# A change to a kernel

A Trainium2 kernel in raw Bass. Each change is traced through the code before it is run; then its result is given, and at the end why.

## The inputs

From the reference program:

~~~python
D_MODEL = 1024
BATCH = 1
SEQ = 512
DEPTH = 2
N_A_LAYERS = DEPTH // 2
N_B_LAYERS = DEPTH - N_A_LAYERS
A_HEADS = 16
A_HEAD_DIM = D_MODEL // A_HEADS
A_QKV_WIDTH = 3 * A_HEADS * A_HEAD_DIM
Q_BLOCK = 128
B_GROUPS = ((128, 1), (512, 4), (2048, 16))
B_N_GROUPS = len(B_GROUPS)
B_HEADS_PER_GROUP = 8
B_HEAD_DIM = 64
B_WINDOW_STEPS = 128
B_Q_WIDTH = B_N_GROUPS * B_HEADS_PER_GROUP * B_HEAD_DIM
B_OUT_WIDTH = B_HEADS_PER_GROUP * B_HEAD_DIM
B_KV_WIDTH = 2 * B_Q_WIDTH
ALIBI_TOTAL_HEADS = B_N_GROUPS * B_HEADS_PER_GROUP
D_FF = 2816
CONV_WIDTH = 3
RMS_EPS = 1e-6
CHUNK = 64
N_EVEN = (DEPTH + 1) // 2
N_ODD = DEPTH // 2
EPS = 1e-6
ROPE_THETA = 10000.0
GM_GROUPS = 4
GM_GROUP_DIM = 128
GM_WIDTH = GM_GROUPS * GM_GROUP_DIM
GM_BLOCK = 128
MLA_HEADS = 8
MLA_Q_RANK = 384
MLA_KV_RANK = 256
MLA_NOPE = 64
MLA_ROPE = 32
MLA_V = 64
MLA_QK = MLA_NOPE + MLA_ROPE
ATTN_BLOCK = 128
EVEN_IN = 2 * GM_WIDTH + MLA_Q_RANK + MLA_KV_RANK + MLA_ROPE
RET_HEADS = 4
def setup_inputs(seed=0):
    out = dict(first_inputs(seed))
    for name, value in second_inputs(seed + 1).items():
        if name != "x":
            out[name + "_2"] = value
    return out
def setup_inputs(seed=0):
    import zlib
    import numpy as np
    out = dict(_drawn_inputs(seed))
    spreads = {}
    factors = {'mla_q_a_norm_2': 4.993,
     'mla_kv_a_norm_2': 3.434,
     'mla_q_norm_2': 4.904,
     'mla_k_norm_2': 5.011,
     'gm_v_norm_2': 3.221,
     'gm_b_s_2': 2.843,
     'ret_out_norm_2': 3.09}
    for name, (base, spread) in spreads.items():
        noise = np.random.default_rng([zlib.crc32(name.encode()), seed]).standard_normal(out[name].shape)
        drawn = base * np.exp(spread * noise) if base else spread * noise
        out[name] = __import__('jax').numpy.asarray(drawn.astype(out[name].dtype))
    for name, factor in factors.items():
        out[name] = (out[name] * factor).astype(out[name].dtype)
    return out
~~~

## The kernel

This version passes the check below. Parts that the changes do not touch are left out, as marked.

~~~python
from contextlib import ExitStack
import numpy as np
import concourse.bass as bass
from concourse import mybir
F32 = mybir.dt.float32
F32R = mybir.dt.float32r
BF16 = mybir.dt.bfloat16
U16 = mybir.dt.uint16
ALU = mybir.AluOpType
ACT = mybir.ActivationFunctionType
AX = mybir.AxisListType.X
S = 512
D = 1024
EPS = 1e-6
NEG = -1.0e38
CT = 8
NRAW = 3
NSP = 4
NSQ = 2
# ... lines 20 to 35 left out
        self.first = 0
# ... lines 37 to 39 left out
        self.first = first
# ... lines 41 to 44 left out
        at = first
# ... lines 46 to 81 left out
    at = 0
    for s in out:
        at = s.place(at)
    return {s.key: s for s in out}, at // CT
class Signal:
    def __init__(self, sem, step=1):
        self.sem, self.step, self.n, self.value, self.known = sem, step, 0, {}, False
# ... lines 89 to 103 left out
    def wait_ge(self, sem, value):
        if value > self.met.get(id(sem), 0):
            self.met[id(sem)] = value
            self.e.wait_ge(sem, value)
# ... lines 108 to 112 left out
class Tiles:
    def __init__(self, nc):
        self.nc = nc
    def sb(self, scope, name, shape, dt=F32):
        return scope.enter_context(self.nc.sbuf_tensor("m_" + name, shape, dt))
    def ring(self, scope, name, n, shape, dt=F32):
        return [self.sb(scope, f"{name}{i}", shape, dt) for i in range(n)]
class Job:
    def __init__(self, n, par, h, segs):
        self.n, self.par, self.h, self.segs = n, par, h, segs
        self.width = sum(s["n"] for s in segs)
class Unit:
    def __init__(self, n, p, part, parts, jobs, g=0):
        self.n, self.p, self.part, self.jobs, self.g = n, p, part, jobs, g
        self.first, self.final = part == 0, part == parts - 1
def causal_units(pairs):
    units, nj = [], 0
    for p in range(pairs):
        for part, qbs in enumerate([(0, 1), (2,), (3,)]):
            jobs = []
            for par in range(2):
                segs, c0 = [], 0
# ... lines 135 to 142 left out
def dilated_units():
    units, nj = [], 0
    for p in range(4):
        for g in (1, 2, 0):
            lots = [[(0, 1), (2, 3)], [(0, 1, 2, 3)], [(0, 1, 2, 3)]][g]
            for part, blks in enumerate(lots):
                jobs = []
                for par in range(2):
                    segs, c0 = [], 0
# ... lines 152 to 156 left out
                    jobs.append(Job(nj, par, 2 * p + par, segs))
                    nj += 1
                units.append(Unit(len(units), p, part, len(lots), jobs, g))
    return units
# ... lines 161 to 167 stand in the diff
SUM_BEFORE = dict(zip(_SUMS[1:], _SUMS))
_ROWS = ["mix0", "ffn0", "mix1", "ffn1", "m2_0", "fm", "qa", "kva", "f2_0", "m2_1", ("ret", 0), ("ret", 1), ("ret", 2),
         ("ret", 3), "f2_1"]
ROW_BEFORE = dict(zip(_ROWS[1:], _ROWS))
def build(nc, a):
    ST, NCH = stages()
    ctx = ExitStack()
    with ctx:
        tl = Tiles(nc)
        sb, ring = tl.sb, tl.ring
        def sem(name, step=1):
            s = Signal(ctx.enter_context(nc.semaphore(name)), step)
            signals.append(s)
            return s
        signals = []
        ps = [ctx.enter_context(nc.psum_tensor(f"ps{i}", [128, 512], F32)) for i in range(8)]
        x = sb(ctx, "x", [128, 8, S])
        xs = sb(ctx, "xs", [128, 8, 2, S], F32R)
        raw = ring(ctx, "raw", NRAW, [128, CT * 128])
        wsp = ring(ctx, "wsp", NSP, [128, 2, CT * 128], F32R)
        cf = sb(ctx, "cf", [128, NCOL])
        ident = sb(ctx, "ident", [128, 128])
# ... lines 190 to 194 left out
        sqs = ring(ctx, "sq", NSQ, [128, S])
        qsum = sb(ctx, "qsum", [128, S])
        rcs = ring(ctx, "rcol", 2, [128, 8])
        gfm = sb(ctx, "gfm", [128, 8])
        line = sb(ctx, "line", [128, 24])
        with ExitStack() as c:
# ... lines 201 to 208 left out
            A_P = ring(c, "A_P", 6, [128, S])
            A_PT = ring(c, "A_PT", 4, [128, S])
# ... lines 211 to 220 left out
        with ExitStack() as c:
# ... lines 222 to 227 left out
            with ExitStack() as c2:
                B_k = sb(c2, "B_k", [128, 12, S])
                B_bias = sb(c2, "B_bias", [128, 2, 512])
                B_P = ring(c2, "B_P", 6, [128, S])
                B_PT = ring(c2, "B_PT", 4, [128, S])
                B_st = ring(c2, "B_st", 6, [128, 16])
        B_rows = qsum
        B_share, B_rest = (sqs[i][:, 384:480].rearrange("p (n g h) -> p n g h", n=4, g=3) for i in range(2))
        with ExitStack() as c:
# ... lines 237 to 255 stand in the diff
            with ExitStack() as c2:
                E_P = ring(c2, "E_P", 6, [128, S])
                E_PT = ring(c2, "E_PT", 4, [128, S])
                E_st = ring(c2, "E_st", 6, [128, 16])
        with ExitStack() as c:
# ... lines 261 to 263 left out
            with ExitStack() as c1:
                O_v = sb(c1, "O_v", [128, 4, 2048])
                with ExitStack() as c2:
                    O_cs = sb(c2, "O_cs", [128, 2, S])
                    O_t = ring(c2, "O_t", 4, [128, S])
                O_D = sb(c1, "O_D", [128, 4, S])
                O_at = ring(c1, "O_at", 8, [128, S])
# ... lines 271 to 276 stand in the diff
            if name == "fm":
                return gfm[:, i:i + 1]
            k = COL[name][0] + i
            return cf[p0:p1, k:k + 1]
# ... lines 281 to 284 left out
        bank_of = {}
        def gathers(nm):
            return F_sum if nm == "m2_0" else qsum
        def bank(*key):
            return ps[bank_of.get(key, 0)]
# ... lines 290 to 310 stand in the diff
            taken = {}
            def take(kind, *key):
                ids = dict(main=(0, 1, 2, 3, 4, 5), side=(6, 7), turn=(4, 5), score=(0, 1, 2, 3), out=(6, 7),
                           osc=(0, 1), opv=(2, 3, 4, 5))[kind]
                n = taken[kind] = taken.get(kind, -1) + 1
                bank_of[key] = b = ids[n % len(ids)]
                return b
# ... lines 318 to 324 left out
            def project(s, half, ready, evacuated, hooks={}):
                at = s.first
                for g in s.groups:
                    own = {m: take("main", s.key, m) for m in g}
                    for k in range(s.K):
                        for m in g:
# ... lines 331 to 341 left out
                                ends.append((s.key, "k", k))
                            if ends:
                                i.then_inc(*s_mm(*ends))
# ... lines 345 to 351 stand in the diff
                    for k in range(s.K):
                        w, o = weights(at // CT), at % CT * 128
                        q.wait_ge(*ready(k))
                        for tb in range(4):
                            t = slice(tb, S, 4) if fourths(ci) else slice(128 * tb, 128 * tb + 128)
                            if k == 0:
                                q.wait_ge(*free[own[tb]])
                            i = mm3(ps[own[tb]][:, :], half(k, 0)[:, t], half(k, 1)[:, t], w[:, 0, o:o + 512],
                                    w[:, 1, o:o + 512], k == 0, k == s.K - 1)
                            ends = []
                            if tb == 3 and at % CT == CT - 4:
                                ends.append(("chunk", at // CT))
                            if k == s.K - 1:
                                ends.append((s.key, ci, tb))
                                free[own[tb]] = evacuated(ci, tb)
# ... lines 367 to 372 stand in the diff
                    q.wait_ge(*free[b])
                    free[b] = s_root[nm]
                    q.wait_ge(*s_ones["ones"])
                    q.wait_ge(*summed)
                    for tb in range(4):
                        i = e.matmul(ps[b][:, tb:tb + 1], tile[:, 128 * tb:128 * tb + 128], ones[:, 0:1],
                                     start=True, stop=True)
                    i.then_inc(*s_stat(nm))
# ... lines 381 to 383 left out
            def row(nm):
                def hook():
                    b = take("side", "row", nm)
                    q.wait_ge(*free[b])
                    q.wait_ge(*s_diag[nm])
                    e.matmul(ps[b][:, :], ones[:, :], diag[:, :], start=True, stop=True).then_inc(*s_row(nm))
                    free[b] = s_rowc[nm]
# ... lines 391 to 397 left out
            def attention(pre, units, spec):
# ... lines 399 to 548 left out
            attention("B", B_units, dict(
                P=B_P, PT=B_PT, before=nothing, among=B_among, to=B_tokens, vready=s_aev["bv", 2, 3],
                ready=lambda u, j: [s_ev["bq", B_tile(u)], s_ev["bk", B_tile(u)]],
                q=lambda u, j, s: B_q[64 * j.par:64 * j.par + 64, B_tile(u), 128 * s["qb"]:128 * s["qb"] + 128],
# ... lines 553 to 555 left out
                evacuated=lambda u: (s_bout if u.g else s_ohi)["B", B_tile(u)]))
            project(ST["bout"], xhalf, lambda k: s_xlo["bmix", k], lambda m: s_x["bout", m])
            ffn("f1", "ffn1", after_outproj("ffn1"))
            hooks = {8: [xstat("fm"), xstat("m2_0")], 15: [row("m2_0")], 22: [row("fm")], 31: [xstat("qa", 3)],
# ... lines 560 to 619 stand in the diff
                v=lambda u, j, kb: E_v[:, kb, 64 * j.h:64 * j.h + 64],
                evacuated=lambda u: s_olo["E", u.p]))
            project(ST["eout"], xhalf, lambda k: s_olo["G", k] if k < 4 else s_olo["E", k - 4], lambda m: s_x["eout", m])
# ... lines 623 to 668 left out
        def vector_program(e):
# ... lines 670 to 678 left out
            def over(s, evacuate):
                for c in s.chunks:
                    lo(c + 2)
                    for g in s.ending[c]:
                        evacuate(g)
# ... lines 684 to 733 left out
            def out_projection(s, nm, gain, before):
                half = len(s.chunks) // 2
# ... lines 736 to 751 left out
            def attention(pre, units, spec):
                P, stt = spec["P"], spec["st"]
                def columns(j):
                    ns = len(j.segs)
                    if pre == "B":
                        return spec["keep"](j)
# ... lines 758 to 764 stand in the diff
                                q.wait_ge(*s_prob[pre, j.n - 6])
                            q.wait_ge(*s_turn[pre, j.n - 6])
                        for si, s in enumerate(j.segs):
                            sc = bank(pre, "score", j.n)[:, s["c0"]:s["c0"] + s["n"]]
                            if pre == "B":
                                q.wait_ge(*spec["biased"](u))
                                i = e.tensor_tensor_reduce(
                                    out=P[j.n % 6][:, s["c0"]:s["c0"] + s["n"]], in0=sc, in1=spec["bias"](u, j, s),
# ... lines 773 to 779 stand in the diff
                    if j.n >= 4:
                        q.wait_ge(*s_pv[pre, (j.n - 4) // 2])
                    e.tensor_copy(spec["PT"][j.n % 4][:, 0:j.width],
                                  bank(pre, "turn", j.n)[:, 0:j.width]).then_inc(*s_vpt((pre, j.n)))
                def normalized(u):
                    for j in u.jobs:
                        ns = len(j.segs)
                        q.wait_ge(*s_exp[pre, j.n])
                        e.reciprocal(stt[j.n % 6][:, 12:12 + ns], columns(j)[0]).then_inc(*s_inv((pre, j.n)))
                    for j in u.jobs:
                        ns, p, st = len(j.segs), P[j.n % 6], stt[j.n % 6]
# ... lines 791 to 812 left out
            def nothing(u):
                pass
            def out_split(pre):
                def out(u):
                    p = u.p if pre == "A" else 4 + u.p
                    q.wait_ge(*s_ohi[pre, u.p])
                    e.tensor_tensor(xs[:, p, 1, :], bank(pre, "out", u.n)[:, :], xs[:, p, 0, :].bitcast(F32),
                                    ALU.subtract).then_inc(*s_olo((pre, u.p)))
                return out
            e.memset(ones[:, :], 1.0).then_inc(*s_ones("ones"))
# ... lines 823 to 828 stand in the diff
            lo(1)
            for k in range(2, 8):
                xlo("mix0", k, "mix0")
            lo(2)
            for k in range(1, 8):
                q.wait_ge(*s_psq["mix0", k])
# ... lines 835 to 983 left out
                chained(p, "top", e.tensor_reduce(top, B_nat[:, :, :, 1, h].rearrange("p n g h -> p n h g"), AX, ALU.min))
# ... lines 985 to 1015 left out
                    e.tensor_copy(B_q[:, t, :], bank("B", "out", u.n)[:, :]).then_inc(*s_bout(("B", t)))
# ... lines 1017 to 1072 left out
            def ei(g):
                for m in g:
# ... lines 1075 to 1091 left out
                    elif m == 5:
                        t = E_t[1]
                        q.wait_ge(*s_mm["ei", 5])
                        q.wait_ge(*s_rowc["m2_0"])
                        e.tensor_tensor(E_kpe[64:128, :], bank("ei", 5)[64:128, :], R[64:128, :], ALU.mult).then_inc(*s_ev(("ei", 5)))
                        q.wait_ge(*s_ev["ei", 5])
                        q.wait_ge(*s_step["gcs", 1])
# ... lines 1099 to 1105 stand in the diff
                        e.tensor_tensor(E_kpe[64:96, :], E_kpe[64:96, :], t[64:96, :], ALU.add).then_inc(*s_step(("kpe", 2)))
                    else:
                        t = E_t[m % 2]
                        if m == 6:
                            q.wait_ge(*s_xlo["cs", 4])
                            q.wait_ge(*s_sq["kva", 1])
# ... lines 1112 to 1122 left out
            def group_norm(tb):
# ... lines 1124 to 1130 left out
                e.tensor_tensor(vv, vv, E_gst[:, tb, 8:12].rearrange("p (g o) -> p g o", o=1).broadcast_to([128, 4, 128]),
                                ALU.mult).then_inc(*s_step(("vn", tb)))
            def ek(g):
                m = g[0]
                q.wait_ge(*s_mm["ek", m])
                q.wait_ge(*s_rowc["kva"])
# ... lines 1137 to 1175 stand in the diff
                if g >= 2:
                    q.wait_ge(*s_olo["G", g - 2])
                e.scalar_tensor_tensor(
                    out=t[:, :].rearrange("p (b t) -> p b t", b=4),
                    in0=bank("gate", g)[:, :].rearrange("p (b t) -> p b t", b=4), scalar=col("gmv", g),
                    in1=E_bB[:, g:g + 1, :].broadcast_to([128, 4, 128]), op0=ALU.mult, op1=ALU.add).then_inc(*s_step(("gate", g)))
# ... lines 1182 to 1208 stand in the diff
                for m in g:
                    q.wait_ge(*s_mm["oi", m])
                    q.wait_ge(*s_rowc["m2_1"])
                    e.tensor_tensor(O_qk[:, m, :], bank("oi", m)[:, :], rb("m2_1")[:, :], ALU.mult).then_inc(*s_ev(("oi", m)))
# ... lines 1213 to 1216 left out
                        e.tensor_tensor(x1, x1, O_cs[:, 0, :], ALU.mult).then_inc(*s_step(("cos", m - 1)))
                        e.tensor_tensor(x2, x2, O_cs[:, 0, :], ALU.mult).then_inc(*s_step(("cos", m)))
                        q.wait_ge(*s_step["cos", m - 1])
                        e.tensor_tensor(x1, x1, O_t[i1][:, :], ALU.subtract).then_inc(*s_step(("rot", m - 1)))
                        q.wait_ge(*s_step["cos", m])
                        e.tensor_tensor(x2, x2, O_t[i2][:, :], ALU.add).then_inc(*s_step(("rot", m)))
# ... lines 1223 to 1269 left out
        def scalar_program(e):
# ... lines 1271 to 1280 left out
            def over(s, evacuate):
                for c in s.chunks:
                    hi(c + 3)
                    for g in s.ending[c]:
                        evacuate(g)
            def nothing(g):
                pass
            def xhi(nm, k, gain, ready, unread=None):
                q.wait_ge(*d_cf["cf"])
                q.wait_ge(*ready)
                if unread:
                    q.wait_ge(*unread)
                e.activation(xs[:, k, 0, :], x[:, k, :], ACT.Copy, scale=col(gain, k)).then_inc(*s_xhi((nm, k)))
            def turn_of(nm, k):
# ... lines 1295 to 1301 stand in the diff
                    out = turn_of(nm, k)
                else:
                    out = gathers(nm)
                    if nm in SUM_BEFORE:
                        q.wait_ge(*s_stat[SUM_BEFORE[nm]])
                q.wait_ge(*ready)
                e.activation(out[:, :], of, ACT.Square, scale=scale).then_inc(*s_sq((nm, k)))
# ... lines 1309 to 1312 left out
            def root(nm, dim, rcol):
                q.wait_ge(*s_stat[nm])
                q.wait_ge(*d_cf["cf"])
                e.activation(rcol[:, 4:8], bank("stat", nm)[:, 0:4], ACT.Sqrt, scale=1.0 / dim,
                             bias=col("eps")).then_inc(*s_root(nm))
# ... lines 1318 to 1339 left out
            def out_projection(s, nm):
                half = len(s.chunks) // 2
# ... lines 1342 to 1352 left out
            def attention(pre, units, spec):
                P, PT, stt = spec["P"], spec["PT"], spec["st"]
                def exps(u):
                    for j in u.jobs:
                        ns, p, st = len(j.segs), P[j.n % 6], stt[j.n % 6]
                        total, top = spec["keep"](j) if pre == "B" else (st[:, 8:8 + ns], st[:, 4:4 + ns])
                        q.wait_ge(*s_top[pre, j.n])
                        if j.n >= 6:
                            q.wait_ge(*s_turn[pre, j.n - 6])
# ... lines 1362 to 1369 stand in the diff
                        q.wait_ge(*s_turn[pre, j.n])
                        if j.n >= 4:
                            q.wait_ge(*s_pv[pre, (j.n - 4) // 2])
                        e.activation(PT[j.n % 4][:, 0:j.width], bank(pre, "turn", j.n)[:, 0:j.width],
                                     ACT.Copy).then_inc(*s_pt((pre, j.n)))
                n = len(units)
                for i in range(n + 3):
                    if 2 <= i <= n + 1 and pre == "B":
                        turned(units[i - 2])
                    if i < n:
                        exps(units[i])
                    spec["among"](i)
                    if i >= 3 and units[i - 3].final:
                        q.wait_ge(*s_pv[pre, units[i - 3].n])
                        spec["out"](units[i - 3])
                    if 2 <= i <= n + 1 and pre != "B":
                        turned(units[i - 2])
            def out_split(pre):
                def out(u):
                    p = u.p if pre == "A" else 4 + u.p
                    e.activation(xs[:, p, 0, :], bank(pre, "out", u.n)[:, :], ACT.Copy).then_inc(*s_ohi((pre, u.p)))
                return out
# ... lines 1392 to 1408 left out
            def rows_out(s, dest, scale, ready):
                def evacuate(g):
                    ci = s.groups.index(g)
                    for tb in range(4):
                        q.wait_ge(*s_mm[s.key, ci, tb])
                        q.wait_ge(*ready(ci))
                        e.activation(dest[:, tb, 512 * ci:512 * ci + 512], bank(s.key, ci, tb)[:, :], ACT.Copy,
                                     scale=scale(ci)[:, tb:tb + 1]).then_inc(*s_aev((s.key, ci, tb)))
                return evacuate
# ... lines 1418 to 1523 left out
            def ei(g):
                for m in g:
                    if m < 5:
# ... lines 1527 to 1529 left out
                        e.activation(E_cs[:, m, 0, :], t[:, :], ACT.Copy, scale=col(nm, k)).then_inc(*s_xhi(("cs", m)))
# ... lines 1531 to 1533 left out
                        if m == 3:
                            root("qa", 384, E_rc[0])
                        if m == 4:
# ... lines 1537 to 1543 stand in the diff
                        q.wait_ge(*s_ev["ei", m])
                        e.activation(E_u[:, m - 6, :], E_t[m % 2][:, :], ACT.Gelu_apprx_tanh).then_inc(*s_soft(("u", m - 6)))
                        if m == 6:
                            row("kva", E_rb[1])
            def eg(g):
                for tb in range(4):
                    q.wait_ge(*s_mm["eg", 0, tb])
                    q.wait_ge(*s_col["both"])
                    e.activation(E_v[:, tb, :], bank("eg", 0, tb)[:, :], ACT.Gelu_apprx_tanh,
                                 scale=rc("m2_0")[:, tb:tb + 1]).then_inc(*s_aev(("eg", 0, tb)))
# ... lines 1554 to 1563 stand in the diff
                    if tb >= 2:
                        q.wait_ge(*s_step["gsum", tb - 2])
                    e.activation(E_t[tb % 2][:, :], E_v[:, tb, :], ACT.Square).then_inc(*s_soft(("gsq", tb)))
                    q.wait_ge(*s_step["gsum", tb])
                    e.activation(E_gst[:, tb, 4:8], E_gst[:, tb, 0:4], ACT.Sqrt, scale=1.0 / 128,
# ... lines 1569 to 1592 stand in the diff
            over(ST["oi"], nothing)
            over(ST["ov"], rows_out(ST["ov"], O_v, lambda ci: rc("m2_1"), lambda ci: s_col["m2_1"]))
# ... lines 1595 to 1627 left out
        def gpsimd_program(e):
            q = Queue(e)
            def load(out, src, d, event):
                e.dma_start(out, src).then_inc(*d(event))
# ... lines 1632 to 1648 left out
            e.memset(B_stat[:, :, :, :, :], 0.0).then_inc(*s_zero("B"))
            for u in B_units:
                if u.first and u.g < 2:
                    a0, a1 = (0, 256) if u.g == 0 else (256, 512)
                    if u.p:
                        q.wait_ge(*s_top["B", B_units[u.n - 3].jobs[-1].n])
# ... lines 1655 to 1673 stand in the diff
                x1, x2 = O_qk[:, m - 1, :], O_qk[:, m, :]
                q.wait_ge(*s_ev["oi", m])
                q.wait_ge(*d_ropeo["ropeo"])
                if m >= 4:
                    q.wait_ge(*s_step["rot", m - 4])
                e.tensor_tensor(O_t[(m - 1) % 4][:, :], x2, O_cs[:, 1, :], ALU.mult).then_inc(*s_rot(("sin", m - 1)))
# ... lines 1680 to 1699 left out
            def load(c):
                if c >= NRAW:
                    q.wait_ge(*s_hi[c - NRAW])
                    q.wait_ge(*s_lo[c - NRAW])
                e.dma_start(raw[c % NRAW][:, :], a["w"][c]).then_inc(*d_w[c % NRAW](("w", c)))
# ... lines 1705 to 1725 left out
def host_consts():
# ... lines 1727 to 1737 left out
    sel = np.zeros((128, 16, 128), f)
# ... lines 1739 to 1743 left out
    bias = np.full((128, 8, 512), NEG, f)
    d0 = i[:, None] + 128 - np.arange(256)[None, :]
    d1 = i[:, None] - i[None, :]
    for h in range(8):
        bias[:, h, 0:256] = np.where((d0 >= 0) & (d0 <= 128), -slopes[0, h] * d0.astype(f), NEG)
# ... lines 1749 to 1757 stand in the diff
        return (np.arange(S, dtype=f)[:, None] * inv[None, :]).astype(np.float64).T
    g = angles(16)
    rp = np.zeros((128, S), f)
# ... lines 1761 to 1859 left out
~~~

## The check

Each version is built for the chip and then run in the instruction-level simulator with its race detector on. The run must end, and the outputs must be finite and agree with the reference within bounds. A version can fail by a data race, a semaphore race, a deadlock, NaN or inf, wrong values, a read of memory that it has not written, or a refusal by the build. The simulator fills memory that was never written with NaN and refuses most reads of bytes that still belong to an earlier tile.

## Change 1, to the kernel above

~~~diff
--- before.py
+++ after.py
@@ -161,7 +161,7 @@
 NORMS = {n: i for i, n in enumerate(["mix0", "ffn0", "mix1", "ffn1", "fm", "m2_0", "f2_0", "m2_1", "f2_1"])}
 SQ_ORDER = [(n, k) for n, K in (("ffn0", 8), ("mix1", 8), ("ffn1", 8)) for k in range(1, K)]
 SQ_ORDER += [(n, k) for k in range(1, 8) for n in ("fm", "m2_0")]
-SQ_ORDER += [("qa", 1), ("qa", 2), ("kva", 1)] + [("eq", k) for k in range(8)]
+SQ_ORDER += [("qa", 1), ("qa", 2), ("kva", 1)]
 SQ_ORDER += [(n, k) for n in ("f2_0", "m2_1", "f2_1") for k in range(1, 8)]
 SQ = {key: n for n, key in enumerate(SQ_ORDER)}
 _SUMS = ["mix0", "ffn0", "mix1", "ffn1", "fm", "qa", "kva", "f2_0", "m2_1", "f2_1"]
@@ -237,19 +237,19 @@
             E_q = sb(c, "E_q", [128, 8, S])
             E_k = sb(c, "E_k", [128, 8, S])
             E_v = sb(c, "E_v", [128, 4, 512])
-            E_r3 = sb(c, "E_r3", [128, S], BF16)
-            E_sel = sb(c, "E_sel", [128, 16, 128], BF16)
+            E_nrm = sb(c, "E_nrm", [128, 4, 32])
             with ExitStack() as c2:
                 E_u = sb(c2, "E_u", [128, 4, S])
                 E_wt = sb(c2, "E_wt", [128, 4, 128])
                 E_bB = sb(c2, "E_bB", [128, 4, 128])
-                E_oneh = sb(c2, "E_oneh", [128, 16, 16])
+                E_oneh = sb(c2, "E_oneh", [128, 4, 32])
                 E_rope = sb(c2, "E_rope", [128, S])
                 E_gcs = [sb(c2, "E_gcs", [128, S]), E_rope]
                 E_kpe = sb(c2, "E_kpe", [128, S])
                 E_cs = sb(c2, "E_cs", [128, 5, 2, S], F32R)
                 E_t = ring(c2, "E_t", 2, [128, S])
-                E_sqk = ring(c2, "E_sqk", 2, [128, S])
+                E_rt = ring(c2, "E_rt", 2, [128, S])
+                E_sqk = ring(c2, "E_sqk", 4, [128, S])
                 E_rb = ring(c2, "E_rb", 2, [128, S])
                 E_rc = ring(c2, "E_rc", 2, [128, 8])
                 E_gst = sb(c2, "E_gst", [128, 4, 12])
@@ -271,6 +271,10 @@
                 O_h = ring(c1, "O_h", 2, [128, S])
             O_go = sb(c, "O_go", [128, 8, 2, S], F32R)
             O_u = ring(c, "O_u", 4, [128, S])
+        E_rows = E_kpe[0:64, :]
+        def E_factor(kind, tb, h, n=1):
+            i = 1 if kind == "k" else 3
+            return E_nrm[:, i, :].rearrange("p (t j r) -> p t j r", t=4, j=2)[:, tb:tb + n, h % 2, h // 2]
         first_squares = A_P + A_PT[0:1]
         A_units, B_units, E_units = causal_units(8), dilated_units(), causal_units(4)
         def col(name, i=0, p0=0, p1=128):
@@ -290,21 +294,22 @@
         d_cf, d_id, d_idb, d_mk = (sem(f"d_{n}", 16) for n in ("cf", "id", "idb", "mk"))
         d_x = [sem(f"d_x{i}", 16) for i in range(4)]
         d_w = [sem(f"d_w{i}", 16) for i in range(NRAW)]
-        d_sel, d_selE = (sem(f"d_{n}", 16) for n in ("sel", "selE"))
+        d_sel = sem("d_sel", 16)
         d_bias = [sem(f"d_bias{g}", 16) for g in range(2)]
         d_gmw, d_gmb, d_oneh, d_rope = (sem(f"d_{n}", 16) for n in ("gmw", "gmb", "oneh", "rope"))
         d_ropeo, d_decay, d_out = (sem(f"d_{n}", 16) for n in ("ropeo", "decay", "out"))
         s_mm, s_stat, s_row, s_score, s_turn, s_pv = (sem(f"s_{n}") for n in ("mm", "stat", "row", "score", "turn", "pv"))
         s_sums, s_gate, s_tok, s_stats, s_back, s_spread, s_scale = (
             sem(f"s_{n}") for n in ("sums", "gate", "tok", "stats", "back", "spread", "scale"))
+        s_cols = sem("s_cols")
         s_hi, s_xhi, s_sq, s_root, s_rowc = (sem(f"s_{n}") for n in ("hi", "xhi", "sq", "root", "rowc"))
         s_conv, s_silu, s_ahi, s_aev, s_soft, s_exp, s_pt, s_ohi = (
             sem(f"s_{n}") for n in ("conv", "silu", "ahi", "aev", "soft", "exp", "pt", "ohi"))
         s_lo, s_xlo, s_x, s_col, s_diag = (sem(f"s_{n}") for n in ("lo", "xlo", "x", "col", "diag"))
         s_ev, s_step, s_tap, s_gated, s_alo, s_olo, s_ones, s_acc = (
             sem(f"s_{n}") for n in ("ev", "step", "tap", "gated", "alo", "olo", "ones", "acc"))
-        s_top, s_inv, s_prob, s_vpt, s_bout = (sem(f"s_{n}") for n in ("top", "inv", "prob", "vpt", "bout"))
-        s_psq, s_zero, s_rot, s_hsum, s_kpe = (sem(f"s_{n}") for n in ("psq", "zero", "rot", "hsum", "kpe"))
+        s_top, s_inv, s_prob, s_vpt, s_bout, s_raw = (sem(f"s_{n}") for n in ("top", "inv", "prob", "vpt", "bout", "raw"))
+        s_psq, s_zero, s_rot, s_hsum, s_kpe, s_qrot = (sem(f"s_{n}") for n in ("psq", "zero", "rot", "hsum", "kpe", "qrot"))
         def tensor_program(e):
             q = Queue(e)
             free = [(s_ones.sem, 0)] * 8
@@ -345,7 +350,7 @@
                             at += 1
                             for hook in hooks.get(at - s.first, ()):
                                 hook()
-            def project_rows(s, half, ready, evacuated, fourths=lambda ci: False):
+            def project_rows(s, half, ready, evacuated, fourths=lambda ci: False, hooks={}):
                 at = s.first
                 for ci, g in enumerate(s.groups):
                     own = [take("main", s.key, ci, tb) for tb in range(4)]
@@ -367,6 +372,8 @@
                             if ends:
                                 i.then_inc(*s_mm(*ends))
                         at += 4
+                        for hook in hooks.get(at - s.first, ()):
+                            hook()
             def stat(nm, tile, summed):
                 def hook():
                     b = take("side", "stat", nm)
@@ -560,60 +567,65 @@
                      44: [row("qa")], 46: [xstat("kva", 2)], 62: [row("kva")]}
             project(ST["ei"], xhalf, lambda k: s_xlo["fm", k], lambda m: s_ev["ei", m], hooks)
             project_rows(ST["eg"], xhalf, lambda k: s_xlo["fm", k], lambda ci, tb: s_aev["eg", ci, tb])
-            b = take("side", "sums")
-            counted = {"n": 0}
-            def sums(tile, h, squared):
+            def pair_sums(kind, p):
                 def hook():
-                    n = counted["n"]
-                    counted["n"] += 1
-                    b = bank_of["sums",]
-                    if n == 0:
+                    if p == 0:
+                        b = take("side", "sums", kind)
                         q.wait_ge(*free[b])
                         q.wait_ge(*d_oneh["oneh"])
-                        free[b] = s_soft["norms"]
-                    q.wait_ge(*squared)
-                    e.matmul(ps[b][0:16, :], E_oneh[0:96, h, :], tile[0:96, :], start=n == 0, stop=n == 15,
-                             skip_group_check=True).then_inc(*s_sums(h))
+                        free[b] = s_soft["rows", kind]
+                    q.wait_ge(*s_sq["e" + kind, 2 * p + 1])
+                    for j in range(2):
+                        i = e.matmul(bank("sums", kind)[32 * j:32 * j + 32, :], E_oneh[0:96, p, :],
+                                     E_sqk[(2 * p + j) % 4][0:96, :], start=p == 0, stop=p == 3, skip_group_check=True)
+                    i.then_inc(*s_sums((kind, p)))
                 return hook
-            def ksum(m):
-                return sums(E_sqk[m % 2], 8 + m, s_sq["ek", m])
-            def qsum(m):
-                return sums(sqs[SQ["eq", m] % NSQ], m, s_sq["eq", m])
+            def columns(kind):
+                def hook():
+                    b = take("side", "columns", kind)
+                    q.wait_ge(*free[b])
+                    q.wait_ge(*s_soft["rows", kind])
+                    for tb in range(4):
+                        i = e.transpose(ps[b][:, 64 * tb:64 * tb + 64], E_rows[:, 128 * tb:128 * tb + 128], ident[0:64, 0:64])
+                    i.then_inc(*s_cols(kind))
+                    free[b] = s_root["E", kind]
+                return hook
+            def key_scale(h):
+                def hook():
+                    b = take("main", "scale", h)
+                    q.wait_ge(*free[b])
+                    q.wait_ge(*s_col["E", "k"])
+                    for tb in range(4):
+                        i = e.matmul(ps[b][0:96, 128 * tb:128 * tb + 128], E_factor("k", tb, h).broadcast_to([128, 96]),
+                                     ident[:, :], start=True, stop=True)
+                    i.then_inc(*s_scale(h))
+                    free[b] = s_step["scale", h]
+                return hook
+            def gate(g):
+                def hook():
+                    b = take("main", "gate", g)
+                    q.wait_ge(*free[b])
+                    q.wait_ge(*s_zero["wt"])
+                    for tb in range(4):
+                        q.wait_ge(*s_step["vn", tb])
+                        i = e.matmul(ps[b][:, 128 * tb:128 * tb + 128], E_v[:, tb, 128 * g:128 * g + 128], E_wt[:, g, :],
+                                     start=True, stop=True)
+                    i.then_inc(*s_gate(g))
+                    free[b] = s_step["gate", g]
+                return hook
             project(ST["ek"], lambda k, i: E_cs[:, 3 + k, i, :], lambda k: s_xlo["cs", 3 + k], lambda m: s_ev["ek", m],
-                    {2 * m + 5: [ksum(m)] for m in range(6)})
+                    {8: [pair_sums("k", 0)], 12: [pair_sums("k", 1)], 16: [pair_sums("k", 2)]})
             project(ST["eq"], lambda k, i: E_cs[:, k, i, :], lambda k: s_xlo["cs", k], lambda m: s_ev["eq", m],
-                    {1: [ksum(6)], 3: [ksum(7)], **{3 * m + 6: [qsum(m)] for m in range(7)}})
-            qsum(7)()
-            for g in range(4):
-                b = take("main", "gate", g)
-                q.wait_ge(*free[b])
-                q.wait_ge(*s_zero["wt"])
-                for tb in range(4):
-                    q.wait_ge(*s_step["vn", tb])
-                    i = e.matmul(ps[b][:, 128 * tb:128 * tb + 128], E_v[:, tb, 128 * g:128 * g + 128], E_wt[:, g, :],
-                                 start=True, stop=True)
-                i.then_inc(*s_gate(g))
-                free[b] = s_step["gate", g]
+                    {4: [pair_sums("k", 3)], 7: [columns("k")], 11: [key_scale(0)], 12: [pair_sums("q", 0), key_scale(1)],
+                     13: [gate(0)], 14: [key_scale(2)], 15: [key_scale(3)], 16: [gate(1)], 17: [key_scale(4)],
+                     18: [pair_sums("q", 1), key_scale(5)], 19: [gate(2)], 20: [key_scale(6)], 21: [key_scale(7)],
+                     22: [gate(3)], 23: [pair_sums("q", 2)]})
             project_rows(ST["ev"], lambda k, i: E_cs[:, 3 + k, i, :], lambda k: s_xlo["cs", 3 + k],
-                         lambda ci, tb: s_aev["ev", ci, tb])
-            def E_scale(h):
-                for name in ("q", "k"):
-                    b = take("turn", "scale", name, h)
-                    q.wait_ge(*free[b])
-                    q.wait_ge(*s_step["r3"])
-                    q.wait_ge(*d_selE["sel"])
-                    e.matmul(ps[b][:, :], E_sel[:, h if name == "q" else 8 + h, :], E_r3[:, :], start=True,
-                             stop=True).then_inc(*s_scale((name, h)))
-                    free[b] = s_step["scale", name, h]
-            def E_before(u):
-                if u.part == 2 and u.p < 3:
-                    E_scale(2 * u.p + 2)
-                    E_scale(2 * u.p + 3)
-            E_scale(0)
-            E_scale(1)
+                         lambda ci, tb: s_aev["ev", ci, tb], hooks={4: [pair_sums("q", 3)]})
+            columns("q")()
             attention("E", E_units, dict(
-                P=E_P, PT=E_PT, before=E_before, among=nothing, to=in_order, vready=s_aev["ev", 0, 3],
-                ready=lambda u, j: [s_step["scale", "q", j.h], s_step["scale", "k", j.h]],
+                P=E_P, PT=E_PT, before=nothing, among=nothing, to=in_order, vready=s_aev["ev", 0, 3],
+                ready=lambda u, j: [s_qrot[j.h], s_step["scale", j.h]],
                 q=lambda u, j, s: E_q[0:96, j.h, 128 * s["qb"]:128 * s["qb"] + 128],
                 k=lambda u, j, s: E_k[0:96, j.h, 0:s["n"]],
                 more=lambda j, s: [(s["n"] - 128, 128, identb[:, :], maskb[:, 1, :])],
@@ -758,7 +770,7 @@
                     return stt[j.n % 6][:, 8:8 + ns], stt[j.n % 6][:, 4:4 + ns]
                 def tops(u):
                     for j in u.jobs:
-                        mx = columns(j)[1]
+                        mx = columns(j)[1] if pre != "E" else stt[j.n % 6][:, 0:len(j.segs)]
                         q.wait_ge(*s_score[pre, j.n])
                         if j.n >= 6:
                             if pre != "B":
@@ -773,7 +785,13 @@
                                     scale=-1.0, scalar=3.0e38, op0=ALU.add, op1=ALU.min, accum_out=mx[:, si:si + 1])
                             else:
                                 i = e.reduce_max(mx[:, si:si + 1], sc, AX, negate=True)
-                        i.then_inc(*s_top((pre, j.n)))
+                        i.then_inc(*(s_raw if pre == "E" else s_top)((pre, j.n)))
+                    if pre == "E":
+                        for j in u.jobs:
+                            ns = len(j.segs)
+                            q.wait_ge(*s_raw[pre, j.n])
+                            e.tensor_tensor(stt[j.n % 6][:, 4:4 + ns], stt[j.n % 6][:, 0:ns],
+                                            E_factor("q", j.segs[0]["qb"], j.h, ns), ALU.mult).then_inc(*s_top((pre, j.n)))
                 def turned(u):
                     j = u.jobs[1]
                     q.wait_ge(*s_turn[pre, j.n])
@@ -823,6 +841,7 @@
             q.wait_ge(*d_cf["cf"])
             e.tensor_tensor(gfm[:, :], cf[:, COL["fin"][0]:COL["fin"][0] + 8], cf[:, COL["m2_0"][0]:COL["m2_0"][0] + 8],
                             ALU.mult).then_inc(*s_ones("gfm"))
+            e.tensor_tensor(line[:, 0:1], col("gq1"), col("gk1"), ALU.mult).then_inc(*s_ones("gqk"))
             lo(0)
             xlo("mix0", 0, "mix0")
             xlo("mix0", 1, "mix0")
@@ -1099,7 +1118,7 @@
                         q.wait_ge(*s_sq["kva", 0])
                         q.wait_ge(*s_xlo["cs", 3])
                         e.tensor_tensor(t[64:96, :], E_kpe[96:128, :], E_gcs[1][96:128, :], ALU.mult).then_inc(*s_step(("kpe", 0)))
-                        q.wait_ge(*s_sq["kpe", 1])
+                        q.wait_ge(*s_sq["kpe", 3])
                         q.wait_ge(*s_step["kpe", 0])
                         e.tensor_tensor(E_kpe[64:96, :], E_kpe[64:96, :], E_gcs[1][64:96, :], ALU.mult).then_inc(*s_step(("kpe", 1)))
                         q.wait_ge(*s_step["kpe", 1])
@@ -1137,39 +1156,13 @@
                 e.tensor_tensor(E_k[0:64, m, :], bank("ek", m)[0:64, :], E_rb[1][0:64, :], ALU.mult).then_inc(*s_ev(("ek", m)))
                 if m % 2:
                     group_norm(m // 2)
-            def eq(g):
-                m = g[0]
-                t = E_t[m % 2]
-                q.wait_ge(*s_mm["eq", m])
-                q.wait_ge(*s_rowc["qa"])
-                e.tensor_tensor(E_q[:, m, :], bank("eq", m)[:, :], E_rb[0][:, :], ALU.mult).then_inc(*s_ev(("eq", m)))
-                q.wait_ge(*s_ev["eq", m])
-                if m >= 2:
-                    q.wait_ge(*s_step["eq", m - 2])
-                e.tensor_tensor(t[64:96, :], E_q[96:128, m, :], E_gcs[0][96:128, :], ALU.mult).then_inc(*s_step(("eqt", m)))
-                q.wait_ge(*s_sq["eq", m])
-                e.tensor_tensor(E_q[64:96, m, :], E_q[64:96, m, :], E_gcs[0][64:96, :], ALU.mult).then_inc(*s_step(("eqc", m)))
-                q.wait_ge(*s_step["eqc", m])
-                e.tensor_tensor(E_q[64:96, m, :], E_q[64:96, m, :], t[64:96, :], ALU.add).then_inc(*s_step(("eq", m)))
-            over(ST["ek"], ek)
-            over(ST["eq"], eq)
-            def piece(i, n):
-                i.then_inc(*s_step(("pieces", n)))
-                q.wait_ge(*s_step["pieces", n])
-            m0, m1 = E_t
-            mid = E_kpe[0:16, 0:256].bitcast(BF16)
-            q.wait_ge(*s_soft["norms"])
-            piece(e.reciprocal(m1[0:16, :], m0[0:16, :]), 0)
-            piece(e.tensor_scalar(m1[0:8, :], m1[0:8, :], 96.0 ** -0.5, None, ALU.mult), 1)
-            q.wait_ge(*s_zero["E"])
-            piece(e.tensor_copy(E_r3[0:16, :], m1[0:16, :]), 2)
-            piece(e.tensor_tensor(m0[0:16, :], m1[0:16, :], E_r3[0:16, :], ALU.subtract), 3)
-            piece(e.tensor_copy(mid[0:16, :], m0[0:16, :]), 4)
-            piece(e.tensor_copy(E_r3[32:48, :], mid[0:16, :]), 5)
-            piece(e.tensor_tensor(m0[0:16, :], m0[0:16, :], mid[0:16, :], ALU.subtract), 6)
-            e.tensor_copy(E_r3[64:80, :], m0[0:16, :]).then_inc(*s_step("r3"))
-            q.wait_ge(*s_step["r3"])
-            for g in range(4):
+            def key_scaled(h):
+                q.wait_ge(*s_scale[h])
+                q.wait_ge(*s_kpe[h])
+                q.wait_ge(*s_ones["gqk"])
+                e.scalar_tensor_tensor(out=E_k[0:96, h, :], in0=bank("scale", h)[0:96, :], scalar=line[0:96, 0:1],
+                                       in1=E_k[0:96, h, :], op0=ALU.mult, op1=ALU.mult).then_inc(*s_step(("scale", h)))
+            def gate(g):
                 t = E_t[g % 2]
                 q.wait_ge(*s_gate[g])
                 q.wait_ge(*d_gmb["gmb"])
@@ -1182,27 +1175,40 @@
                 q.wait_ge(*s_step["gate", g])
                 q.wait_ge(*s_soft["u", g])
                 e.tensor_tensor(t[:, :], t[:, :], E_u[:, g, :], ALU.mult).then_inc(*s_step(("gated", g)))
+            def gate_low(g):
                 q.wait_ge(*s_ohi["G", g])
-                e.tensor_tensor(xs[:, g, 1, :], t[:, :], xs[:, g, 0, :].bitcast(F32), ALU.subtract).then_inc(*s_olo(("G", g)))
+                e.tensor_tensor(xs[:, g, 1, :], E_t[g % 2][:, :], xs[:, g, 0, :].bitcast(F32),
+                                ALU.subtract).then_inc(*s_olo(("G", g)))
+            def eq(g):
+                m = g[0]
+                n = m - 3
+                if 0 <= n < 4:
+                    key_scaled(2 * n)
+                q.wait_ge(*s_mm["eq", m])
+                q.wait_ge(*s_rowc["qa"])
+                e.tensor_tensor(E_q[:, m, :], bank("eq", m)[:, :], E_rb[0][:, :], ALU.mult).then_inc(*s_ev(("eq", m)))
+                q.wait_ge(*s_ev["eq", m])
+                if m >= 2:
+                    q.wait_ge(*s_qrot[m - 2])
+                e.tensor_tensor(E_rt[m % 2][64:96, :], E_q[96:128, m, :], E_gcs[0][96:128, :], ALU.mult).then_inc(*s_step(("eqt", m)))
+                if m == 2:
+                    q.wait_ge(*s_root["E", "k"])
+                    e.reciprocal(E_nrm[:, 1, :], E_nrm[:, 0, :]).then_inc(*s_col(("E", "k")))
+                if 0 <= n < 4:
+                    key_scaled(2 * n + 1)
+                if n > 0:
+                    gate_low(n - 1)
+                if 0 <= n < 4:
+                    gate(n)
+            over(ST["ek"], ek)
+            over(ST["eq"], eq)
             over(ST["ev"], lambda g: None)
-            def E_scaled(h):
-                for name, t in (("q", E_q), ("k", E_k)):
-                    q.wait_ge(*s_scale[name, h])
-                    if name == "q":
-                        q.wait_ge(*s_step["eq", h])
-                    else:
-                        q.wait_ge(*s_kpe[h])
-                    e.scalar_tensor_tensor(out=t[0:96, h, :], in0=bank("scale", name, h)[0:96, :],
-                                           scalar=col("gq1" if name == "q" else "gk1", 0, 0, 96), in1=t[0:96, h, :],
-                                           op0=ALU.mult, op1=ALU.mult).then_inc(*s_step(("scale", name, h)))
-            E_scaled(0)
-            E_scaled(1)
-            q.wait_ge(*s_kpe[7])
-            def E_before(u):
-                if u.part == 2 and u.p < 3:
-                    E_scaled(2 * u.p + 2)
-                    E_scaled(2 * u.p + 3)
-            attention("E", E_units, dict(P=E_P, st=E_st, before=E_before, among=nothing, out=out_split("E")))
+            q.wait_ge(*s_root["E", "q"])
+            e.reciprocal(E_nrm[:, 2, :], E_nrm[:, 2, :]).then_inc(*s_step("qinv"))
+            q.wait_ge(*s_step["qinv"])
+            e.tensor_scalar(E_nrm[:, 3, :], E_nrm[:, 2, :], 96.0 ** -0.5, None, ALU.mult).then_inc(*s_col(("E", "q")))
+            q.wait_ge(*s_col["E", "q"])
+            attention("E", E_units, dict(P=E_P, st=E_st, before=nothing, among=nothing, out=out_split("E")))
             out_projection(ST["eout"], "f2_0", "f2_0", lambda m: s_x["fin", m])
             ffn_gated(2, "f2", "f2_0", "eout", "m2_1", "m2_1")
             def oi(g):
@@ -1295,7 +1301,7 @@
                 n = SQ[nm, k]
                 if n >= NSQ:
                     before = SQ_ORDER[n - NSQ]
-                    q.wait_ge(*(s_sums[before[1]] if before[0] == "eq" else s_acc[before]))
+                    q.wait_ge(*s_acc[before])
                 return sqs[n % NSQ]
             def square(nm, k, of, ready, scale=1.0):
                 if k:
@@ -1362,8 +1368,9 @@
                         of = p if pre == "B" else bank(pre, "score", j.n)
                         for si, s in enumerate(j.segs):
                             c = slice(s["c0"], s["c0"] + s["n"])
+                            scale = E_factor("q", s["qb"], j.h) if pre == "E" else -1.0 if pre == "B" else 1.0
                             i = e.activation(p[:, c], of[:, c], ACT.Exp, bias=top[:, si:si + 1],
-                                             scale=-1.0 if pre == "B" else 1.0, accum_out=total[:, si:si + 1])
+                                             scale=scale, accum_out=total[:, si:si + 1])
                         i.then_inc(*s_exp((pre, j.n)))
                 def turned(u):
                     for j in u.jobs[:1] if pre == "B" else u.jobs:
@@ -1537,7 +1544,7 @@
                             row("qa", E_rb[0])
                     elif m == 5:
                         q.wait_ge(*s_ev["ei", 5])
-                        for i in range(2):
+                        for i in range(4):
                             e.activation(E_sqk[i][64:96, :], E_kpe[64:96, :], ACT.Square).then_inc(*s_sq(("kpe", i)))
                         root("kva", 256, E_rc[1])
                     else:
@@ -1554,10 +1561,10 @@
             def ek(g):
                 m = g[0]
                 q.wait_ge(*s_ev["ek", m])
-                q.wait_ge(*s_sq["kpe", m % 2])
-                if m >= 2:
-                    q.wait_ge(*s_sums[8 + m - 2])
-                e.activation(E_sqk[m % 2][0:64, :], E_k[0:64, m, :], ACT.Square).then_inc(*s_sq(("ek", m)))
+                q.wait_ge(*s_sq["kpe", m % 4])
+                if m >= 4:
+                    q.wait_ge(*s_sums["k", (m - 4) // 2])
+                e.activation(E_sqk[m % 4][0:64, :], E_k[0:64, m, :], ACT.Square).then_inc(*s_sq(("ek", m)))
                 if m % 2:
                     tb = m // 2
                     q.wait_ge(*s_aev["eg", 0, tb])
@@ -1569,24 +1576,33 @@
                                  bias=col("eps")).then_inc(*s_soft(("groot", tb)))
             def eq(g):
                 m = g[0]
-                out = turn_of("eq", m)
+                q.wait_ge(*(s_sums["k", 2 + m // 2] if m < 4 else s_sums["q", (m - 4) // 2]))
                 q.wait_ge(*s_ev["eq", m])
-                e.activation(out[0:96, :], E_q[0:96, m, :], ACT.Square).then_inc(*s_sq(("eq", m)))
+                e.activation(E_sqk[m % 4][0:96, :], E_q[0:96, m, :], ACT.Square).then_inc(*s_sq(("eq", m)))
+                if m == 0:
+                    rows("k")
+                elif m == 1:
+                    mean_roots("k")
+                elif m >= 4:
+                    q.wait_ge(*s_step["gated", m - 4])
+                    e.activation(xs[:, m - 4, 0, :], E_t[m % 2][:, :], ACT.Copy).then_inc(*s_ohi(("G", m - 4)))
+            def rows(kind):
+                q.wait_ge(*s_sums[kind, 3])
+                if kind == "q":
+                    q.wait_ge(*s_cols["k"])
+                e.activation(E_rows[:, :], bank("sums", kind)[0:64, :], ACT.Copy).then_inc(*s_soft(("rows", kind)))
+            def mean_roots(kind):
+                q.wait_ge(*s_cols[kind])
+                e.activation(E_nrm[:, 0 if kind == "k" else 2, :].rearrange("p (t j r) -> p t j r", t=4, j=2),
+                             bank("columns", kind)[:, 0:256].rearrange("p (t j r) -> p t j r", t=4, j=2)[:, :, :, 0:4],
+                             ACT.Sqrt, scale=1.0 / 96, bias=col("eps")).then_inc(*s_root(("E", kind)))
             over(ST["ei"], ei)
             over(ST["eg"], eg)
             over(ST["ek"], ek)
             over(ST["eq"], eq)
-            q.wait_ge(*s_sums[7])
-            q.wait_ge(*s_step["eq", 6])
-            e.activation(E_t[0][0:16, :], bank("sums")[0:16, :], ACT.Sqrt, scale=1.0 / 96,
-                         bias=col("eps", 0, 0, 16)).then_inc(*s_soft("norms"))
-            for g in range(4):
-                q.wait_ge(*s_step["gated", g])
-                e.activation(xs[:, g, 0, :], E_t[g % 2][:, :], ACT.Copy).then_inc(*s_ohi(("G", g)))
-            def ev(g):
-                q.wait_ge(*s_gate[3])
-                rows_out(ST["ev"], E_v, lambda ci: E_rc[1], lambda ci: s_col["kva"])(g)
-            over(ST["ev"], ev)
+            rows("q")
+            mean_roots("q")
+            over(ST["ev"], rows_out(ST["ev"], E_v, lambda ci: E_rc[1], lambda ci: s_col["kva"]))
             attention("E", E_units, dict(P=E_P, PT=E_PT, st=E_st, among=nothing, out=out_split("E")))
             out_projection(ST["eout"], "f2_0")
             ffn_gated(2, "f2", "m2_1", "m2_1")
@@ -1655,19 +1671,23 @@
                     load(B_bias[:, :, a0:a1], a["biasB"][:, 2 * u.p:2 * u.p + 2, a0:a1], d_bias[u.g], ("bias", u.p))
             margins(1, s_mm["bout", 7])
             q.wait_ge(*s_mm["f1.dn1", 7])
-            load(E_sel[:, :, :].bitcast(U16), a["sel"], d_selE, "sel")
             load(E_wt[:, :, :], a["gmw"], d_gmw, "gmw")
             load(E_bB[:, :, :], a["gmb"], d_gmb, "gmb")
             load(E_oneh[:, :, :], a["oneh"], d_oneh, "oneh")
             load(E_rope[:, :], a["ropem"], d_rope, "rope")
-            e.memset(E_r3[:, :], 0.0).then_inc(*s_zero("E"))
-            q.wait_ge(*s_zero["E"])
             q.wait_ge(*d_gmw["gmw"])
             e.memset(E_wt[64:128, :, 0:64], 0.0).then_inc(*s_zero("wt"))
             q.wait_ge(*s_zero["wt"])
             for m in range(8):
                 q.wait_ge(*s_step["kpe", 2])
                 e.tensor_copy(E_k[64:96, m, :], E_kpe[64:96, :]).then_inc(*s_kpe(m))
+            for m in range(8):
+                part = E_q[64:96, m, :]
+                q.wait_ge(*s_step["eqt", m])
+                q.wait_ge(*s_sq["eq", m])
+                e.tensor_tensor(part, part, E_gcs[0][64:96, :], ALU.mult).then_inc(*s_qrot(("cos", m)))
+                q.wait_ge(*s_qrot["cos", m])
+                e.tensor_tensor(part, part, E_rt[m % 2][64:96, :], ALU.add).then_inc(*s_qrot(m))
             q.wait_ge(*s_mm["f2.dn1", 7])
             load(O_cs[:, :, :], a["ropeo"], d_ropeo, "ropeo")
             for m in range(1, 16, 2):
@@ -1749,9 +1769,9 @@
         bias[:, h, 256:384] = np.where(d1 >= 0, -slopes[1, h] * (4 * d1).astype(f), NEG)
         bias[:, h, 384:512] = np.where((d1 >= 0) & (d1 % 4 == 0), -slopes[2, h] * (4 * d1).astype(f), NEG)
     o["biasB"] = bias
-    oneh = np.zeros((128, 16, 16), f)
-    for h in range(16):
-        oneh[:, h, h] = 1.0
+    oneh = np.zeros((128, 4, 32), f)
+    for p in range(4):
+        oneh[:, p, p] = 1.0
     o["oneh"] = oneh
     def angles(half):
         inv = (10000.0 ** (-np.arange(half, dtype=np.float64) / half)).astype(f)
~~~

### Trace

1. Hunks in order.
- `SQ_ORDER` loses the eight `eq` entries.
- `E_r3`, `E_sel` go; `E_nrm` [128,4,32] (outer scope), `E_rt` x2, `E_sqk` x4, `E_oneh` [128,4,32] come.
- `E_rows = E_kpe[0:64, :]`; `E_factor` views slot 1 or 3 of `E_nrm`.
- Semaphores: `d_selE` goes; `s_cols`, `s_raw`, `s_qrot` come.
- `project_rows` gains hooks.
- Tensor: `pair_sums`, `columns` (side banks 6, 7), `key_scale`, `gate` (main banks 0-5) as hooks.
- Vector `tops` scales the E maximum; `line[:, 0:1]` = gq1·gk1; the `kpe` wait goes to 3; new `eq`, `key_scaled`, `gate_low`.
- Scalar: `turn_of`, Exp scale pointer, four `kpe` squares, `ek`, `eq`, `rows`, `mean_roots`; the `ev` wrapper goes.
- GpSimd: q rotation added; two loads/memsets removed.
- Host `oneh` reshaped.

2. Space. Outer scope: −1024 −4096 +512 = −4608 bytes a partition. Inner: −512 +4096 +4096 = +7680. Net +3072; the total cannot be formed from the printed lines.

3. Side banks. With "sums k" in bank X (hook 8 of `ek`), "columns k" gets Y (eq hook 7), "sums q" X (hook 12), "columns q" Y. Each retake waits on `free[b]`: `s_soft["rows","k"]` for X, `s_root["E","k"]` for Y. The E `out` banks (6, 7) share `free`, holding `rows q` and `root E q`. No overlap remains.

4. Accumulation in `pair_sums`. j=0 writes partitions 0-31, j=1 writes 32-63, each with `start=p == 0`. The Trainium skill ("PSUM — Partial Sum Buffer") states that the clear covers only the quadrants written, so the two groups are independent. Row 32j+p holds head 2p+j; other rows get zeros from `oneh`. After the transpose, column 64·tb+32j+r matches `t=4, j=2` with r=32; `[:, :, :, 0:4]` fills 4·2·4 = 32 values, and `E_factor` takes j = h%2, r = h//2. The indices agree.

5. `E_sqk` ring. Scalar `ek(4)` overwrites slot 0 after `s_sums["k",0]`, `ek(7)` slot 3 after `("k",1)`. `eq(0)` writes [0:96] of slot 0 after `("k",2)` (heads 4, 5), `eq(2)` slot 2 after `("k",3)`, `eq(7)` after `("q",1)`. Rows 64:96 carry the four `kpe` squares until then. Every overwrite follows its last reader.

6. `E_rows` aliases `E_kpe[0:64]`; other users touch partitions 64-127 only. `rows("k")` writes it first; `rows("q")` waits on `s_cols["k"]`. The fp32 transpose [64,128] with `ident[0:64, 0:64]` gives [128,64] in PSUM; shapes match.

7. Does `eq` deadlock? K=3; with one m a group (`m = g[0]`), m ends at step 3(m+1). The chunk endings are in left-out lines; with CT=8 they would be m 0,1 | 2,3,4 | 5,6,7, in order.
- Hook 4 needs square `ek 7`, done before scalar `eq`.
- Scalar `eq(0)` → `rows("k")` needs hook 4; hook 7 needs those rows; `eq(1)` → `mean_roots("k")` needs hook 7.
- Vector `eq(2)` (step 9) writes slot 1 of `E_nrm`; hook 11 waits on it.
- Main takes after m3 (bank a): scale0 a+1, scale1 a+2, m4 a+3, gate0 a+4, scale2 a+5, scale3 a, m5 a+1, gate1 a+2, scale4 a+3, scale5 a+4, m6 a+5, gate2 a, scale6 a+1, scale7 a+2, m7 a+3, gate3 a+4.
- scale5 (hook 18) needs `gate 0`, done in vector `eq(3)`, needing only hook 13. m6 needs scale2, freed in `eq(4)`. gate2 (19) needs scale3, `eq(4)`. scale7 (21) needs `gate 1`, `eq(4)`, after `gate_low(0)`, which needs scalar `eq(4)`, which needs hook 12. m7 needs scale4, `eq(5)`. gate3 needs scale5, `eq(5)`.
- Hook 23 needs square `eq 5`, after `gated 0` and `sums q 0`.
Every wait points backwards; no cycle appears.

8. `E_t` in the gates. `gate(n)` runs after `gate_low(n-1)` and waits `s_olo["G", g-2]`. `gate(0)` in `eq(3)` writes `E_t[0]`, last written as a `gsq` square and read by `group_norm`, whose `vn` steps the gate matmuls wait on before `s_gate`. `gate_low(3)` runs in `eq(7)` after scalar's `gated 3` copy. This closes.

9. Removed wait `s_gate[3]` before `ev` overwrites `E_v`. `rows_out` waits on `s_mm["ev", 0, tb]`; those matmuls are issued after gate(3) at hook 22, and the Trainium skill ("PSUM — Partial Sum Buffer") states that matmuls complete in program order. The reads of `E_v` by the gates are therefore finished.

10. GpSimd rotation. `part *= cos` waits on `eqt m` and the square `eq m`; the add waits on `s_qrot["cos", m]`, as "GPSIMD Engine Reference" of the Trainium skill requires between Pool instructions. Both inputs start at partition 64. Vector overwrites `E_rt[m%2]` after `s_qrot[m-2]`; vector's concurrent read of rows 96:128 is of other partitions. `E_gcs[0]` is ordered by way of `eqt m`.

11. Scope reuse. `E_P`, `E_PT`, `E_st` overlay the first inner scope: 12288+8192+384 bytes, which covers `E_u` (8192), `E_wt`, `E_bB`, `E_oneh`, `E_rope`, `E_gcs`, `E_kpe`, part of `E_cs`. Six tiles of 2048 end at 12288 = `E_u`+`E_wt`+`E_bB`; `E_PT` spans 12288-20480. The removed `q.wait_ge(*s_kpe[7])` is replaced by `key_scaled(7)`. A new late reader exists: GpSimd reads `E_gcs` (offset 14848-16896) up to `qrot cos 7`. `E_PT[1]` (14336-16384) and `E_PT[2]` overlay it if allocation is sequential. Scalar `turned` writes `E_PT[1]` for job 1 after `s_turn[E,1]`, whose chain holds `s_qrot[1]`. Does anything later enter? Vector `eq(7)` waited on `s_qrot[5]`. In the scalar loop, non-B `turned(units[0])` runs at i=2 after `exps(units[2])`; units 0-2 are pair 0, heads 0 and 1. Tensor's scores for pair 3 come far later. No printed wait carries `s_qrot[6]` or `s_qrot[7]` to that write.

12. Other routes from GpSimd's last rotations. GpSimd increments only `s_qrot` there; consumers are vector (`m-2`, up to 5) and `ready` per head. `rows("q")` depends on squares, which precede the rotation. So the reads of `E_gcs[0][64:96]` for m=6, 7 are unordered against the write of `E_PT[1]` on all partitions: job 1's width is 128+256 = 384 columns, 1536 bytes, 14336-15872, overlapping `E_gcs` from 14848. The tensor `attention` body is left out and may hold a further wait. In the passing code the removed `s_kpe[7]` line served exactly this role for GpSimd's last read.

13. Values. `line[:, 0:1]` is read after `s_ones["gqk"]`; gq1·gk1 moved onto k is the same product; exp(r·s − r·max) is exact for r > 0, and `tops` waits on `s_raw`.

14. Weighing. Counts, banks, indices and waits of steps 3-10 close. The fault found is step 12: a scalar write of `E_PT[1]` over `E_gcs` with no path from GpSimd's last reads. It rests on the overlay arithmetic and on no unseen wait. In time GpSimd would finish long before, so values would likely be right, but the ordering is missing. The forecast is a data race early in attention E.

Verdict before the run: it fails with a data race (chance of passing: 40 in 100).

### Result

The version failed with a data race.

~~~text
RaceCondition: Single-core race (core 0)
WRITE(m_E_PT1) without proper synchronization with prior op READ(m_E_gcs) which is Pool instruction #64, but this WRITE is only synchronized with Pool instructions through #61.
Prior Instruction I-20750 :  PL TensorTensor wait:S[s_sq]>=65 out=[dt.float32@m_E_q_set+265728:[[4096, 32], [1, 512]]] in=[dt.float32@m_E_q_set+265728:[[4096, 32], [1, 512]], dt.float32@m_E_gcs_set+32768:[[512, 32], [1, 512]]] op=AluOpType.mult  update:S[s_qrot]++1
Current Instruction I-19537 : ACT Activation wait:S[s_turn]>=82 out=[dt.float32@m_E_PT1_set:[[512, 128], [1, 384]]] in=[dt.float32@ps5_set:[[512, 128], [1, 384]], 0, 1, 0] func=ActivationFunctionType.Copy  update:S[s_pt]++1
~~~

## Trying a fix

Step 12 found it: Pool #64 is `s_qrot["cos", 7]` reading `E_gcs[0]`, and #61 is `s_qrot[5]`, the last one vector `eq(7)` awaited. A vector wait on `s_qrot[7]` before `attention("E", ...)` supplies the order for every later overlay write.

~~~diff
--- before.py
+++ after.py
@@ -1209,4 +1209,5 @@
             e.tensor_scalar(E_nrm[:, 3, :], E_nrm[:, 2, :], 96.0 ** -0.5, None, ALU.mult).then_inc(*s_col(("E", "q")))
             q.wait_ge(*s_col["E", "q"])
+            q.wait_ge(*s_qrot[7])
             attention("E", E_units, dict(P=E_P, st=E_st, before=nothing, among=nothing, out=out_split("E")))
             out_projection(ST["eout"], "f2_0", "f2_0", lambda m: s_x["fin", m])
~~~

Scalar writes `E_P` and `E_PT` only after `s_top["E", 0]`, which vector now raises after GpSimd's last rotation. That rotation needs only `eqt 7` and the square `eq 7`, both issued before, so no cycle arises, and no space is added. `E_rt` is covered as well. The remaining risk is a second fault later in attention E, such as the new `s_raw` order or the scaled maxima. Chance of passing: 87 in 100.

The patched version passed the check.

The run confirms that vector's `s_qrot[7]` wait orders the scalar writes through `s_top`; the patched version was not run on a chip. The patch cures the fault and keeps the whole change. Vector's E maxima, even those of pair 0, now wait for the last rotation of head 7. A `q.wait_ge(*s_qrot[7])` in scalar's program before `attention("E", ...)` is another place.

## Why change 1 failed

The rule is the message's: a write needs a semaphore chain from every earlier read of its bytes on another engine. In the passing kernel vector itself read `E_gcs[0]` before `tops`, and `q.wait_ge(*s_kpe[7])` covered GpSimd's last instruction there.

If GpSimd's last two multiplies by `E_gcs[0]` ran after that write, they would multiply the first 256 columns of rows 64:96 of `E_q`, for heads 6 and 7, by probabilities.

The trace in hindsight. Step 12 decided it, naming both buffers, the 384 columns and the gap after `s_qrot[5]`. The count of step 11 holds: 12288+8192+384 = 20864 bytes cover `E_u`, `E_wt`, `E_bB`, `E_oneh` (to 12800), `E_rope` (to 14848), `E_gcs` (to 16896), `E_kpe` (to 18944) and part of `E_cs`.

Steps 7, 11 and 12 rested on left-out lines (chunk endings, sequential allocation, tensor `attention`). The message settles that the two tiles overlap and that no hidden wait orders the write; the patched version's pass bears out step 7's finding of no deadlock. Step 14's "GpSimd would finish long before" is a guess, not run. Step 10 reads the page it names too widely: the page asks for a wait where a Pool instruction reads partitions that a different core wrote, and here the multiply and the add both work on partitions 64 to 95 from the same start.

To carry over. When work on a tile of a closing scope moves to another engine in raw Bass, find that engine's last access to the tile and check that a chain of waits orders it before the first write to the tiles of the next scope that reuse its bytes. A lagged wait such as `m - 2` by itself leaves the last two trips uncovered.
